# A change to a kernel

A Trainium2 kernel in raw Bass. Each change is traced through the code before it is run; then its result is given, and at the end why.

## The inputs

From the reference program:

~~~python
D_MODEL = 1024
BATCH = 1
SEQ = 1024
DEPTH = 2
HEAD_DIM = 64
ATTN_HEADS = 8
ATTN_KV_HEADS = 2
ATTN_GROUP = ATTN_HEADS // ATTN_KV_HEADS
WINDOW = 128
ATTN_BLOCK = 128
ROPE_THETA = 10000.0
RET_HEADS = 4
RET_DK = 64
RET_DV = 64
RET_CHUNK = 128
GLA_HEADS = 4
GLA_DK = 32
GLA_DV = 64
GLA_CHUNK = 64
GLA_GATE_RANK = 16
GLA_GATE_NORMALIZER = 16.0
EPS = 1e-6
ATTN_W = ATTN_HEADS * HEAD_DIM
RET_W = RET_HEADS * RET_DV
GLA_W = GLA_HEADS * GLA_DV
D_MIX = ATTN_W + RET_W + GLA_W
IN_SIZES = (
    ATTN_HEADS * HEAD_DIM, ATTN_KV_HEADS * HEAD_DIM, ATTN_KV_HEADS * HEAD_DIM, ATTN_W,
    RET_HEADS * RET_DK, RET_HEADS * RET_DK, RET_HEADS * RET_DV, RET_W,
    GLA_HEADS * GLA_DK, GLA_HEADS * GLA_DK, GLA_HEADS * GLA_DV, GLA_W,
    GLA_GATE_RANK,
)
D_IN = sum(IN_SIZES)
IN_SPLITS = [int(s) for s in np.cumsum(IN_SIZES)[:-1]]
CTX_LEN = 256
GRID_W = 64
ATTN_WIDTH = D_MODEL // 2
SGU_WIDTH = D_MODEL // 4
FOURIER_WIDTH = D_MODEL // 4
SGU_HEAD_DIM = 64
def setup_inputs(seed=0):
    out = dict(first_inputs(seed))
    for name, value in second_inputs(seed + 1).items():
        if name != "x":
            out[name + "_2"] = value
    return out
def setup_inputs(seed=0):
    import zlib
    import numpy as np
    out = dict(_drawn_inputs(seed))
    spreads = {}
    factors = {'b_mod': 2.882,
     'pre_norm_gain': 3.61,
     'post_norm_gain': 6.476,
     'attn_sinks': 8.0,
     'gla_gate_b': 8.0,
     'gla_norm_gain': 8.0,
     'g_pre_mix_2': 3.226,
     'sink_2': 64.0,
     'b_sgu_2': 39.45,
     'g_sgu_2': 63.909,
     'g_mix_2': 2.868,
     'g_post_mix_2': 2.831,
     'g_pre_ff_2': 2.906,
     'g_post_ff_2': 2.858}
    for name, (base, spread) in spreads.items():
        noise = np.random.default_rng([zlib.crc32(name.encode()), seed]).standard_normal(out[name].shape)
        drawn = base * np.exp(spread * noise) if base else spread * noise
        out[name] = __import__('jax').numpy.asarray(drawn.astype(out[name].dtype))
    for name, factor in factors.items():
        out[name] = (out[name] * factor).astype(out[name].dtype)
    return out
~~~

## The kernel

This version passes the check below. Parts that the changes do not touch are left out, as marked.

~~~python
from contextlib import ExitStack
from functools import partial
import numpy as np
import concourse.bass as bass
from concourse import mybir
F32 = mybir.dt.float32
F32R = mybir.dt.float32r
BF16 = mybir.dt.bfloat16
I32 = mybir.dt.int32
U8 = mybir.dt.uint8
ALU = mybir.AluOpType
ACT = mybir.ActivationFunctionType
AX_X = mybir.AxisListType.X
P = 128
D = 1024
KB = D // P
SEQ = 1024
W = 512
NB = SEQ // W
NT = W // P
DEPTH = 2
UNITS = DEPTH * NB
EPS = 1e-6
GQ, GK, GV, RQ, RV, RK, AK, AQ, AV, GATE1, OUT1, CH1 = 0, 1, 2, 4, 6, 8, 10, 11, 15, 16, 24, 32
ROPED = [4, 5, 8, 9, 10, 11, 12, 13, 14]
ROPE1 = len(ROPED)
GATE_RANK = 16
LEVELS = 7
ATT_SCALE = 64 ** -0.5
HEAD_PAIRS = [0, 4, 1, 5, 2, 6, 3, 7]
LOGIT_AT, DIAG_AT = 4, 6
LEVEL_AT = [8, 9, 10, 11, 12, 14, 16]
FINAL_AT = [18, 19, 20, 21, 22]
RET_AT = [23, 24, 25, 26, 27]
SCORE_AT = [30 + 2 * j for j in range(8)]
TURN_AT = [33 + 2 * j for j in range(8)]
VALUE_AT = [35 + 2 * j for j in range(7)] + [48]
ROPE_AT = [2 * c + 3 for c in ROPED]
V_AT = 34
HEAD_SUM_AT = [30, 31, 38, 39]
HEAD_ORDER = [2, 3, 0, 1]
MIX_ORDER = [6, 4, 5, 7, 0, 1, 2, 3]
CTX = 256
GRID_W = 64
TOKENS = SEQ + CTX
VEC = 3
MOD1, MOD2 = 3 * KB, 6 * KB
MODS = DEPTH * (MOD1 + MOD2)
MOD_FIRST = 2 * KB
MOD_GROUP = 4
MOD_RING = 4
V2, K2, GV2, U2, Q2, F2 = 0, 1, 2, 4, 6, 10
IN2 = 12
FF_GROUPS = 4
FF_CH = 8
FF2 = FF_GROUPS * 2 * FF_CH
CH2 = IN2 + KB + FF2
DFT = 16
A1, B1, G1, A2, B2, G2 = range(0, 48, 8)
C_A, C_B, C_G, C_GB, C_GN, C_ONE, C_SINK = 0, 8, 16, 24, 25, 26, 32
NCOL1 = 40
class Sig:
    def __init__(self, sem, per=0, start=0):
        self.sem, self.per, self.start = sem, per, start
    def after(self, it, n):
        if isinstance(it, int):
            return self.sem, self.start + it * self.per + n
        return self.sem, it * self.per + (self.start + n)
    @property
    def one(self):
        return self.sem, 1
class Chain:
    def __init__(self, eng, sem):
        self.eng, self.sem, self.base, self.n = eng, sem, 0, 0
        self.reg, self.per, self.trips = 0, 0, 1
    def enter(self, reg, trips, per):
        self.base, self.n = self.base + self.n, 0
        self.reg, self.per, self.trips = reg, per, trips
    def leave(self):
        assert self.n == self.per, (self.n, self.per)
        self.base, self.n = self.base + self.per * self.trips, 0
        self.reg, self.per, self.trips = 0, 0, 1
    def link(self, ins):
        self.n += 1
        ins.then_inc(self.sem, 1)
        value = self.base + self.n
        self.eng.wait_ge(self.sem, value if isinstance(self.reg, int) else self.reg * self.per + value)
def constants():
    f = np.float32
    c = {}
    c["ident"] = np.eye(P, dtype=f)
    c["ones"] = np.ones((P, P), f)
    half = np.arange(P) // 64
    c["vector_rows"] = (np.arange(P)[:, None] % 32 == np.arange(VEC)[None, :]).astype(f)
    c["ones64"] = (half[:, None] == half[None, :]).astype(f)
    inv_a = (10000.0 ** (-np.arange(0, 64, 2, dtype=np.float64) / 64)).astype(f)
    steps = np.arange(32, dtype=f) * f(1 / 31)
    steps[-1] = 1
    inv_r = f(1) / np.power(10000.0, steps.astype(np.float64)).astype(f)
    turned = np.where(np.arange(P) % 64 < 32, -1, 1).astype(f)
    c["inv_freq"] = np.stack([np.tile(inv_a, 4) * turned, np.tile(inv_r, 4) * turned], 1)
    i, j = np.arange(P)[:, None], np.arange(2 * P)[None, :]
    rel = i + P - j
    ok = (rel >= 0) & (rel < P)
    c["mask1"] = np.stack([np.where(ok & (j >= P), 0, -1e30), np.where(ok, 0, -1e30)], 1).astype(f)
    log_g = np.log(1.0 - 2.0 ** (-5.0 - np.arange(4)))
    idx = np.arange(P, dtype=np.float64)
    diff = idx[None, :] - idx[:, None]
    dm = np.where(diff >= 0, np.exp(log_g[:, None, None] * np.maximum(diff, 0)), 0) * 64 ** -0.5
    c["ret_mask"] = dm.transpose(1, 0, 2).astype(f)
    qd = np.exp(log_g[:, None] * (idx + 1))
    c["ret_qdecay"] = np.stack([qd[2 * n + half] for n in range(2)], 1).astype(f)
    kd = np.exp(log_g[:, None] * (P - 1 - idx)) * 64 ** -0.5
    c["ret_kdecay"] = np.repeat(kd.T, 64, axis=1).astype(f)
    c["ret_cdecay"] = np.stack([np.exp(log_g * P)[2 * n + half] for n in range(2)], 1).astype(f)
    c["gla_heads"] = (np.arange(P)[:, None] // 32 == np.arange(256)[None, :] // 64).astype(f)
    m = np.zeros((P, LEVELS, P), np.uint8)
    a = np.arange(P)
    for lv in range(LEVELS):
        s = 64 >> lv
        m[:, lv] = (a[:, None] // s % 2 == 0) & (a[None, :] // s == a[:, None] // s + 1)
    c["gla_mask"] = m
    inv = (10000.0 ** (-np.arange(16, dtype=np.float64) / 16)).astype(f)
    tok = np.arange(SEQ)
    row, column = (tok // GRID_W).astype(f), (tok % GRID_W).astype(f)
    ang = np.concatenate([inv[:, None] * row[None], inv[:, None] * column[None]])
    ang = np.tile(ang, (4, 1)).astype(np.float64)
    c["rope2"] = np.stack([np.cos(ang), np.sin(ang) * turned[:, None]], 1).astype(f)
    i, j = np.arange(P)[:, None], np.arange(3 * P)[None, :] - P
    band = np.abs(j - i) <= P
    c["mask2"] = np.stack([np.where(ok, 0, -1e30) for ok in (band & (j >= 0), band, band & (j < P))], 1).astype(f)
    w = 2 * np.pi * np.outer(np.arange(64), np.arange(64)) / 64
    two = np.kron(np.eye(2), np.ones((64, 64)))
    c["dft_dims"] = (np.concatenate([np.tile(np.cos(w), (2, 2)) * two, np.tile(np.sin(w), (2, 2)) * two], 1) / 256).astype(f)
    w = 2 * np.pi * (np.outer(np.arange(SEQ), np.arange(SEQ)) % SEQ) / SEQ
    c["dft_tokens"] = np.stack([chunked(v.astype(f)).reshape(-1, 2, P, SEQ) for v in (np.cos(w), -np.sin(w))], 1)\
        .reshape(-1, P, SEQ)
    w = 2 * np.pi * (np.outer(np.arange(CTX), np.arange(CTX)) % CTX) / CTX
    both = np.stack([2 * np.cos(w), -2 * np.sin(w)])
    c["dft_ctx"] = both.reshape(2, 2, P, CTX).transpose(2, 0, 1, 3).astype(f)
    return c
TWO_PI = 2 * np.pi
C1 = 6.28125
C2 = 0.0019350051879882812
C3 = TWO_PI - C1 - C2
MAGIC = 12582912.0
PI_IN = 3.1415925
def mod_products(nc, bank, at, cact, ring, slot):
    for k in range(KB):
        j = k % 4
        last = nc.tensor.matmul(bank[32 * j:32 * j + 32, at:at + P], cact[:, k, :], ring[:, slot, k * P:(k + 1) * P],
                                start=(k < 4), stop=(k >= 4))
    return last
def load_and_modulate(nc, t, a, sem):
    groups = MOD_FIRST // MOD_GROUP
    with ExitStack() as ctx:
        def sb(name, shape, dt=F32):
            return ctx.enter_context(nc.sbuf_tensor(name, shape, dt))
        ring = sb("first_ring", [P, MOD_FIRST, D])
        pos_f, ang, turns, arg = sb("pos_f", [P, SEQ]), sb("ang", [P, SEQ]), sb("turns", [P, SEQ]), sb("arg", [P, 4, SEQ])
        pos_i = arg[:, 3, :].bitcast(I32)
        cvec, inv, sinks = sb("cvec", [P, KB, VEC]), sb("inv", [P, 2]), sb("sinks", [P, DEPTH, 8])
        mask_f, ga_raw = sb("mask_f", [P, 2, 2 * P]), sb("ga_raw", [P, DEPTH, P])
        row = sb("first_row", [P, 2, MOD_GROUP * P])
        psR = [ctx.enter_context(nc.psum_tensor(f"psR{n}", [P, 512], F32)) for n in range(2)]
        psM = ctx.enter_context(nc.psum_tensor("psM", [P, 512], F32))
        vec_in, pos_in, bias_in, small_in = sem("vec_in"), sem("pos_in"), sem("bias_in"), sem("small_in")
        chunk_in = [sem(f"mod_chunk_in{n}") for n in range(groups)]
        cact_ready, args_ready, sines = sem("cact_ready"), sem("args_ready"), sem("sines")
        summed, row_ready, turned = sem("first_summed"), sem("first_row_ready"), sem("mod_turned_first")
        ga_high = sem("ga_high")
        block = ctx.enter_context(nc.Block())
        @block.sync
        def _(sp):
            sp.dma_start(cvec[:], a["c"]).then_inc(vec_in, 16)
            sp.dma_start(t["vector_rows"][:], a["vector_rows"]).then_inc(vec_in, 16)
            for m in range(MOD_GROUP):
                sp.dma_start(ring[:, m, :], a["w_mod"][m]).then_inc(chunk_in[0], 16)
            sp.dma_start(pos_i, a["positions"]).then_inc(pos_in, 16)
            sp.dma_start(inv[:], a["inv_freq"]).then_inc(pos_in, 16)
            for m in range(MOD_GROUP, MOD_FIRST):
                sp.dma_start(ring[:, m, :], a["w_mod"][m]).then_inc(chunk_in[m // MOD_GROUP], 16)
            for m in range(MOD_RING):
                sp.dma_start(t["mod_ring"][:, m, :], a["w_mod"][MOD_FIRST + m]).then_inc(t["mod_in"][m], 16)
            for n in range(4):
                sp.wait_ge(sines, n + 1)
                for b in range(NB):
                    sp.dma_start(t["rope_tables"][b, :, n, :], arg[:, n, b * W:(b + 1) * W]).then_inc(t["rope_saved"], 16)
            sp.wait_ge(t["rope_saved"], 16 * 4 * NB)
        @block.scalar
        def _(act):
            act.dma_start(t["x"][:, :, 0:W], a["x"][:, :, 0:W]).then_inc(t["x_in"], 16)
            for dst, name in ((t["mod_bias"], "b_mod"), (t["gains1"], "gains1")):
                act.dma_start(dst[:], a[name]).then_inc(bias_in, 16)
            for dst, name in ((sinks, "sinks1"), (mask_f, "mask1"), (ga_raw, "w1_gate")):
                act.dma_start(dst[:], a[name]).then_inc(small_in, 16)
            for name in CONSTS1:
                act.dma_start(t[name][:], a[name]).then_inc(t["const_in"], 16)
            act.dma_start(t["x"][:, :, W:], a["x"][:, :, W:]).then_inc(t["x_in"], 16)
            act.wait_ge(vec_in, 32)
            act.wait_ge(cact_ready, 1)
            nc.scalar.activation(t["cact"][:, :, 0:VEC], cvec[:], ACT.Silu).then_inc(cact_ready, 1)
            for g in range(groups):
                act.wait_ge(summed, MOD_GROUP * (g + 1))
                if g >= 2:
                    act.wait_ge(turned, g - 1)
                nc.scalar.activation(row[:, g % 2, :], psR[g % 2][:], ACT.Copy).then_inc(row_ready, 1)
            act.wait_ge(small_in, 16 * 3)
            nc.scalar.activation(t["ga_hi"][:], ga_raw[:], ACT.Copy).then_inc(ga_high, 1)
            for n in range(4):
                act.wait_ge(args_ready, n + 1)
                nc.scalar.activation(arg[:, n, :], arg[:, n, :], ACT.Sin).then_inc(sines, 1)
            act.wait_ge(t["const_in"], 16 * len(CONSTS1))
            act.wait_ge(t["x_in"], 32)
        @block.tensor
        def _(pe):
            def to_columns(g):
                pe.wait_ge(row_ready, g + 1)
                for c in range(MOD_GROUP):
                    at = VEC * (g * MOD_GROUP + c)
                    last = nc.tensor.matmul(psM[:, at:at + VEC], row[:, g % 2, c * P:(c + 1) * P], t["vector_rows"][:],
                                            start=True, stop=True)
# ... lines 223 to 272 left out
    at, cols = l * MOD1, t["cols1"]
# ... lines 274 to 277 left out
    at, cols = l * MOD1, t["cols1"]
# ... lines 279 to 281 left out
    at = DEPTH * MOD1 + l * MOD2
# ... lines 283 to 289 left out
def first_block(nc, t, a, sem):
    with ExitStack() as ctx:
        def sb(name, shape, dt=F32):
            return ctx.enter_context(nc.sbuf_tensor(name, shape, dt))
# ... lines 294 to 322 left out
        lin0, lin1 = (ctx.enter_context(nc.psum_tensor(f"lin{n}", [P, 512], F32)) for n in range(2))
        quad = ctx.enter_context(nc.psum_tensor("quad", [P, 2048], F32))
        bankE = ctx.enter_context(nc.psum_tensor("bankE", [P, 512], F32))
        bankM = ctx.enter_context(nc.psum_tensor("bankM", [P, 512], F32))
# ... lines 327 to 329 left out
        def mixed(j):
            return rq[:, j, :] if j < 2 else gv[:, :, (j - 2) * P:(j - 1) * P]
        def like(v, j):
            return v if j < 2 else v.rearrange("p (t k) -> p t k", k=P)
        def sig(name, per, start=0):
            return Sig(sem(name), per, start)
# ... lines 336 to 368 left out
        def a_col(no, k):
            return cols1[:, no // NB, C_A + k:C_A + k + 1] if no < UNITS else t["cols2"][:, 0, 0, A1 + k:A1 + k + 1]
        def b_col(no, k):
            return cols1[:, no // NB, C_B + k:C_B + k + 1] if no < UNITS else t["cols2"][:, 0, 0, B1 + k:B1 + k + 1]
        def group_of(it, s):
            return it * mod_groups + s // 4
        def mod_source(m):
            return a["w_mod"][m] if m < DEPTH * MOD1 else a["w_ada"][m - DEPTH * MOD1]
# ... lines 377 to 410 left out
        def _(pool):
# ... lines 412 to 452 left out
            def mixers(it, at):
                if at == DIAG_AT:
                    pool.wait_ge(*bsum_ready.after(it, 1))
                    distance(it, 0)
                    distance(it, 1)
                if at == DIAG_AT + 1:
                    keys(it, 0)
                if at in LEVEL_AT:
                    lv = LEVEL_AT.index(at)
                    if lv + 1 < LEVELS:
                        keys(it, lv + 1)
                    if lv + 2 <= LEVELS:
                        distance(it, lv + 2)
                    if lv == LEVELS - 1:
                        pool.wait_ge(*eb_ready.after(it, 1))
                        nc.gpsimd.tensor_tensor(qe, gq[:], eb, ALU.mult).then_inc(*qe_ready.one)
                        pool.wait_ge(*e_ready.after(it, LEVELS + 1))
                        nc.gpsimd.tensor_tensor(khat, gk[:], zed[:, LEVELS % 2], ALU.mult).then_inc(*kh_ready.one)
                if at in RET_AT[:NT]:
                    n = RET_AT.index(at)
                    if n == 0:
                        decayed_queries(it, 0)
                        decayed_queries(it, 1)
                    elif n + 1 < NT:
                        decayed_queries(it, n + 1)
                if at - 1 in SCORE_AT:
                    normalized(it, SCORE_AT.index(at - 1))
# ... lines 480 to 492 left out
        def _(act):
# ... lines 494 to 538 left out
            def gla_final(it, n):
                if n < NT:
                    act.wait_ge(*kh_done.after(it, n + 1))
                    if n >= 2:
                        act.wait_ge(*g_out.after(it, n - 1))
                    nc.scalar.activation(khT[:, n % 2, :], bankE[:, 0:P], ACT.Copy).then_inc(*kh_evac.one)
                if n:
                    m = n - 1
                    act.wait_ge(*g_out.after(it, n))
                    nc.scalar.activation(gv[:, m, :], four[2 * (m % 2) + 1][:, 0:256], ACT.Copy).then_inc(*g_evac.one)
# ... lines 549 to 569 left out
            def mixers(it, at):
                if at == LOGIT_AT - 1:
                    act.wait_ge(*ga_done.after(it, 1))
                    nc.scalar.activation(ga[:], bankE[0:GATE_RANK, :], ACT.Copy).then_inc(*ga_ready.one)
                if at == LOGIT_AT:
                    log_decay(it)
                if at == DIAG_AT + 1:
                    decay(it, 0)
                    decay(it, 1)
                if at in LEVEL_AT:
                    lv = LEVEL_AT.index(at)
                    if lv + 2 <= LEVELS:
                        decay(it, lv + 2)
                    if lv == 2:
                        nc.scalar.activation(eb, bsum[:], ACT.Exp).then_inc(*eb_ready.one)
                        nc.scalar.activation(elast[:], bsum[:, P - 1::P], ACT.Exp).then_inc(*eb_ready.one)
                if at in FINAL_AT:
                    gla_final(it, FINAL_AT.index(at))
                if at == FINAL_AT[-1] + 2:
                    act.wait_ge(*g_evac.after(it, NT))
                    head_squares(it, 0)
                if at in RET_AT[1:]:
                    m = RET_AT.index(at) - 1
                    act.wait_ge(*r_out.after(it, m + 1))
                    nc.scalar.activation(rq[:, :, m * P:(m + 1) * P], bankE[:, 0:256].rearrange("p (c n) -> p c n", n=P),
                                         ACT.Copy).then_inc(*r_evac.one)
                if at == RET_AT[-1] + 2:
                    act.wait_ge(*r_evac.after(it, NT))
                    act.wait_ge(*kh_done.after(it, NT))
                    head_squares(it, 2)
                if at in SCORE_AT:
                    exponentials(it, SCORE_AT.index(at))
                if at in HEAD_SUM_AT:
                    head_root(it, HEAD_SUM_AT.index(at))
                if at == V_AT:
                    act.wait_ge(*v_turned.after(it, 1))
                    act.wait_ge(*carried.after(it, 1))
                    nc.scalar.activation(av[:, 1:, :].rearrange("p t n -> p (t n)"), bankE[:], ACT.Copy).then_inc(*v_ready.one)
                if at in TURN_AT:
                    transposed(it, TURN_AT.index(at))
# ... lines 610 to 707 left out
        def _(dve):
# ... lines 709 to 778 left out
            def retention(it, n):
                if n < NT:
                    dve.wait_ge(*r_scores.after(it, n + 1))
                    if n >= 2:
                        dve.wait_ge(*r_out.after(it, n - 1))
                    else:
                        dve.wait_ge(*g_out.after(it, NT))
                    by_parity = scm[:, n % 2].rearrange("p (c a) i -> p a c i", a=2)
                    nc.vector.tensor_tensor(by_parity, quad[:, 0:1024].rearrange("p (a c i) -> p a c i", a=2, i=P)[:, :, 0:2, :],
                                            t["ret_mask"][:].rearrange("p (c a) i -> p a c i", a=2), ALU.mult)
                    nc.vector.tensor_tensor(kd[:, n % 2], four[2][:, 0:256], t["ret_kdecay"][:], ALU.mult).then_inc(*r_kd.one)
                if n:
                    dve.wait_ge(*r_out.after(it, n))
                    link(nc.vector.tensor_tensor(rnew[:], four[3][:, 0:256].rearrange("p (c v) -> p c v", c=2),
                                                 ones64[:].rearrange("p (o v) -> p o v", o=1).to_broadcast([P, 2, P]), ALU.mult))
                    for c in range(2):
                        last = nc.vector.scalar_tensor_tensor(rstate[:, c, :], rstate[:, c, :], t["ret_cdecay"][:, c:c + 1],
                                                              rnew[:, c, :], ALU.mult, ALU.add)
                    last.then_inc(*r_state.one)
                    dve.wait_ge(*r_state.after(it, n))
# ... lines 799 to 879 left out
            def mixers(it, at):
                if at == ROPE_AT[-1]:
                    rotate(it, ROPE1 - 1)
                if at == LOGIT_AT + 1:
                    log_sums(it)
                if at == DIAG_AT:
                    diagonal(it)
                if at == DIAG_AT + 1:
                    queries(it, 0)
                if at in LEVEL_AT:
                    lv = LEVEL_AT.index(at)
                    if lv + 1 < LEVELS:
                        queries(it, lv + 1)
                    pick(it, lv)
                if at in FINAL_AT[1:]:
                    gla_state(it, FINAL_AT.index(at) - 1)
                if at in RET_AT:
                    retention(it, RET_AT.index(at))
                if at in HEAD_SUM_AT[1::2]:
                    n = HEAD_SUM_AT.index(at)
                    head_scale(it, n - 1)
                    head_scale(it, n)
                if at in SCORE_AT:
                    maximum(it, SCORE_AT.index(at))
                if at - 1 in SCORE_AT:
                    denominator(it, SCORE_AT.index(at - 1))
                if at in TURN_AT:
                    transposed(it, TURN_AT.index(at))
                if at in VALUE_AT[1::2]:
                    attended(it, VALUE_AT.index(at) // 2)
                if at in ROPE_AT[:-1]:
                    rotate(it, ROPE_AT.index(at))
# ... lines 912 to 955 left out
        def _(pe):
            def high_products(it, c, ks=range(KB), when=None):
                if ks[0] == 0 or c in (OUT1, OUT1 + 1):
                    pe.wait_ge(*lin_free.after(it, c + 1))
                    pe.wait_ge(*w_hi.after(it, c + 1))
                for k in ks:
                    if when:
                        pe.wait_ge(*when(k))
                    for h in (h_hi, h_lo):
                        last = nc.tensor.matmul(bank[c % 2], whi[:, c % 2, k * P:(k + 1) * P], h[:, k, :],
                                                start=(k == 0 and h is h_hi), stop=False)
                last.then_inc(*hi_used.one)
            def low_products(it, c):
                pe.wait_ge(*w_split.after(it, c + 1))
                for k in range(KB):
                    last = nc.tensor.matmul(bank[c % 2], wlo[:, c % 2, k * P:(k + 1) * P], h_hi[:, k, :],
                                            start=False, stop=(k == KB - 1))
                last.then_inc(*lin_done.one)
            def token_half(it, c, half):
                if half == 0:
                    pe.wait_ge(*lin_free.after(it, c + 2))
                    pe.wait_ge(*w_hi.after(it, c + 2))
                for n, (h, w) in enumerate(((h_hi, whi), (h_lo, whi), (h_hi, wlo))):
                    if n == 2 and half == 0:
                        pe.wait_ge(*w_split.after(it, c + 2))
                    for tile in (half, half + 2):
                        for k in range(KB):
                            at = tile % 2 * 256
                            last = nc.tensor.matmul(bank[tile // 2][:, at:at + 256].rearrange("p (c n) -> p c n", n=P),
                                                    h[:, k, tile * P:(tile + 1) * P], w[:, 0:2, k * P:(k + 1) * P],
                                                    start=(k == n == 0), stop=(k == KB - 1 and n == 2))
                    if half and n:
                        last.then_inc((hi_used if n == 1 else lin_done).sem, 2)
# ... lines 989 to 1005 left out
                        if k == KB - 1 and n:
                            last.then_inc(*(hi_used if n == 1 else lin_done).one)
                    if k < KB - 1:
                        last.then_inc(*h_used.one)
            def gate_rank(it):
                l = it // NB
                for k in range(KB):
                    at = slice(k * GATE_RANK, (k + 1) * GATE_RANK)
                    for n, (w, h) in enumerate(((t["ga_hi"], h_hi), (t["ga_hi"], h_lo), (t["ga_lo"], h_hi))):
                        last = nc.tensor.matmul(bankE[0:GATE_RANK, :], w[:, l, at], h[:, k, :],
                                                start=(k == 0 and n == 0), stop=(k == KB - 1 and n == 2))
                last.then_inc(*ga_done.one)
            def x_summed(no):
                pe.wait_ge(*x_add.after(no, KB - 1))
                nc.tensor.matmul(four[0], ones[:], x_total, start=True, stop=True).then_inc(*x_sum.one)
            def y_summed(it):
                pe.wait_ge(*y_add.after(it, KB - 1))
                nc.tensor.matmul(four[1], ones[:], y_total, start=True, stop=True).then_inc(*y_sum.one)
            def level(it, lv):
                pe.wait_ge(*lk_ready.after(it, lv + 1))
                pe.wait_ge(*lq_ready.after(it, lv + 1))
                pe.wait_ge(*g_picked.after(it, lv + 1))
                for n in range(NT):
                    for h in range(4):
                        rows = slice(32 * h, 32 * h + 32)
                        last = nc.tensor.matmul(four[h][:, n * P:n * P + 64], lk[rows, lv % 2, n * P:(n + 1) * P],
                                                lq[rows, lv % 2, n * 64:(n + 1) * 64], start=True, stop=True)
                last.then_inc(*g_scored.one)
            def diagonal(it):
                pe.wait_ge(*sig_ready.after(it, 1))
                if it:
                    pe.wait_ge(*y_rstd.after(it - 1, 1))
                for n in range(NT):
                    part = slice(n * P, (n + 1) * P)
                    for h in range(4):
                        rows = slice(32 * h, 32 * h + 32)
                        last = nc.tensor.matmul(four[h][:, part], gk[rows, part], gq[rows, part], start=True, stop=True)
                last.then_inc(*g_scored.one)
            def gla_final(it, n):
                if n < NT:
                    if n == 0:
                        pe.wait_ge(*kh_ready.after(it, 1))
                        pe.wait_ge(*ga_ready.after(it, 1))
                    else:
                        pe.wait_ge(*kh_evac.after(it, n))
                    nc.tensor.transpose(bankE[:, 0:P], khat[:, n * P:(n + 1) * P], ident[:]).then_inc(*kh_done.one)
                if n:
                    m = n - 1
                    pe.wait_ge(*kh_evac.after(it, m + 1))
                    if m == 0:
                        pe.wait_ge(*qe_ready.after(it, 1))
                        pe.wait_ge(*g_picked.after(it, LEVELS + 1))
                    else:
                        pe.wait_ge(*g_state.after(it, m))
                    if m >= 2:
                        pe.wait_ge(*g_evac.after(it, m - 1))
                    out = four[2 * (m % 2) + 1]
                    nc.tensor.matmul(four[2 * (m % 2)][:, 0:256], khT[:, m % 2, :], gv[:, m, :], start=True, stop=True)
                    for c in range(2):
                        both = slice(c * P, (c + 1) * P)
                        nc.tensor.matmul(out[:, both], gstate[:, both], qe[:, m * P:(m + 1) * P],
                                         start=True, stop=False, skip_group_check=True)
                        for h in (2 * c, 2 * c + 1):
                            half = slice(64 * (h % 2), 64 * (h % 2) + 64)
                            last = nc.tensor.matmul(out[half, both], gv[:, m, 64 * h:64 * h + 64], gsc[:, NT * h + m, :],
                                                    start=False, stop=(h % 2 == 1), skip_group_check=True)
                    last.then_inc(*g_out.one)
            def retention(it, n):
                if n < NT:
                    part = slice(n * P, (n + 1) * P)
                    if n:
                        pe.wait_ge(*r_kd.after(it, n))
                    else:
                        pe.wait_ge(*rope_done.after(it, 4))
                        pe.wait_ge(*g_state.after(it, NT))
                        pe.wait_ge(*g_evac.after(it, NT))
                    for c in range(2):
                        for a_ in range(2):
                            half = slice(64 * a_, 64 * a_ + 64)
                            nc.tensor.matmul(four[a_][:, c * P:(c + 1) * P], rk[half, c, part], rq[half, c, part],
                                             start=True, stop=True)
                    for c in range(2):
                        last = nc.tensor.transpose(four[2][:, c * P:(c + 1) * P], rk[:, c, part], ident[:])
                    last.then_inc(*r_scores.one)
                if n:
                    m = n - 1
                    pe.wait_ge(*r_kd.after(it, m + 1))
                    pe.wait_ge(*r_qd.after(it, m + 1))
                    if m:
                        pe.wait_ge(*r_state.after(it, m))
                        pe.wait_ge(*r_evac.after(it, m))
                    else:
                        pe.wait_ge(*kh_evac.after(it, NT))
                    for c in range(2):
                        both = slice(c * P, (c + 1) * P)
                        nc.tensor.matmul(four[3][:, both], kd[:, m % 2, both], rv[:, m, both], start=True, stop=True)
                    for c in range(2):
                        both = slice(c * P, (c + 1) * P)
                        nc.tensor.matmul(bankE[:, both], rstate[:, c, :], qd[:, m % 2, c, :],
                                         start=True, stop=False, skip_group_check=True)
                        for h in (2 * c, 2 * c + 1):
                            half = slice(64 * (h % 2), 64 * (h % 2) + 64)
                            last = nc.tensor.matmul(bankE[half, both], rv[:, m, 64 * h:64 * h + 64], scm[:, m % 2, h, :],
                                                    start=False, stop=(h % 2 == 1), skip_group_check=True)
                    last.then_inc(*r_out.one)
            def head_sum(it, n):
                pe.wait_ge(*head_sq_ready.after(it, n + 1))
                if n in (0, 2):
                    pe.wait_ge(*mod_out.after(it * mod_groups + HEAD_SUM_AT[n] // 8, 1))
                else:
                    pe.wait_ge(*head_log.after(it, n))
                nc.tensor.matmul(bankM[:], ones64[:], head_sq[HEAD_ORDER[n]], start=True, stop=True).then_inc(*head_summed.one)
            def score(it, j):
                n, pair = j // 2, j % 2
                if j == 0:
                    pe.wait_ge(*r_kd.after(it, NT))
                    pe.wait_ge(*rope_done.after(it, 7))
                elif j == 1:
                    pe.wait_ge(*rope_done.after(it, ROPE1))
                if j:
                    pe.wait_ge(*exp_done.after(it, j))
                for i in range(2):
                    for kv in range(2):
                        half = slice(64 * kv, 64 * kv + 64)
                        last = nc.tensor.matmul(four[kv][:, i * 256:i * 256 + 256], aq[half, 2 * pair + i, n * P:(n + 1) * P],
                                                ak[half, n * P:n * P + 2 * P], start=True, stop=True)
                last.then_inc(*s_ready.one)
            def turn_probs(it, j):
                pe.wait_ge(*pn_ready.after(it, j + 1))
                if j:
                    pe.wait_ge(*pt_evac_a.after(it, j))
                    pe.wait_ge(*pt_evac_d.after(it, j))
                else:
                    pe.wait_ge(*r_state.after(it, NT))
                for kb in range(2):
                    for g in range(4):
                        last = nc.tensor.transpose(four[2 + kb][:, g * P:(g + 1) * P], probs[j % 2][:, g, kb * P:(kb + 1) * P],
                                                   ident[:])
                last.then_inc(*pt_done.one)
            def values(it, j):
                n, pair = j // 2, j % 2
                pe.wait_ge(*pt_evac_a.after(it, j + 1))
                pe.wait_ge(*pt_evac_d.after(it, j + 1))
                if j == 0:
                    pe.wait_ge(*v_ready.after(it, 1))
                if n and pair == 0:
                    pe.wait_ge(*ao_done.after(it, n))
                for kb in range(2):
                    for kv in range(2):
                        half = slice(64 * kv, 64 * kv + 64)
                        last = nc.tensor.matmul(bankE[half, 256 * pair:256 * pair + 256], av[:, n + kb, half],
                                                probsT[j % 2][:, kb, 256 * kv:256 * kv + 256], start=(kb == 0), stop=(kb == 1))
                last.then_inc(*pv_done.one)
            def turn_values(it):
                pe.wait_ge(*v_raw.after(it, 1))
                pe.wait_ge(*r_evac.after(it, NT))
                for n in range(NT):
                    last = nc.tensor.transpose(bankE[:, n * P:(n + 1) * P], turn[:, 1, n * P:(n + 1) * P], ident[:])
                last.then_inc(*v_turned.one)
            def mod_step(it, s):
                g = group_of(it, s)
                if s % 4 < 2:
                    if s % 4 == 0 and g:
                        pe.wait_ge(*mod_out.after(g - 1, 1))
                        for n in (1, 3):
                            if s == HEAD_SUM_AT[n] // 2 + 1:
                                pe.wait_ge(*head_log.after(it, n + 1))
                    for c in (2 * (s % 4), 2 * (s % 4) + 1):
                        pe.wait_ge(mod_in[c], 16 * (g + 1))
                        mod_products(nc, bankM, c * P, cact, mod_ring, c).then_inc(*mod_summed.one)
                elif s % 4 == 2:
                    pe.wait_ge(*mod_row_ready.after(g, 1))
                    for c in range(MOD_GROUP):
                        last = nc.tensor.matmul(bankM[:, VEC * c:VEC * c + VEC], mod_row[:, c * P:(c + 1) * P], t["vector_rows"][:],
                                                start=True, stop=True)
                    last.then_inc(*mod_turned.one)
            def mixers(it, at):
                if at == 2:
                    gate_rank(it)
                if at == LOGIT_AT:
                    pe.wait_ge(*ga_ready.after(it, 1))
                    nc.tensor.matmul(four[0], t["gate_w"][:, it // NB, :], ga[:], start=True, stop=True).then_inc(*logit_done.one)
                if at == DIAG_AT:
                    diagonal(it)
                if at in LEVEL_AT:
                    level(it, LEVEL_AT.index(at))
                if at in FINAL_AT:
                    gla_final(it, FINAL_AT.index(at))
                if at in RET_AT:
                    retention(it, RET_AT.index(at))
                if at in HEAD_SUM_AT:
                    head_sum(it, HEAD_SUM_AT.index(at))
                if at == V_AT:
                    turn_values(it)
                if at in SCORE_AT:
                    score(it, SCORE_AT.index(at))
                if at in TURN_AT:
                    turn_probs(it, TURN_AT.index(at))
                if at in VALUE_AT:
                    values(it, VALUE_AT.index(at))
            x_summed(0)
            for it in range(UNITS):
                for s in range(OUT1):
                    mod_step(it, s)
                    mixers(it, 2 * s)
                    if s in (GV, RV):
                        token_half(it, s, 0)
                    elif s in (GV + 1, RV + 1):
                        token_half(it, s - 1, 1)
                    else:
                        high_products(it, s, when=(lambda k: h_ready.after(it, k + 1)) if s == 0 else None)
                        if it and s == 0:
                            y_summed(it - 1)
                        mixers(it, 2 * s + 1)
                        low_products(it, s)
                mod_step(it, OUT1)
                mixers(it, 2 * OUT1)
                for c in range(2):
                    pe.wait_ge(*lin_free.after(it, OUT1 + c + 1))
                    pe.wait_ge(*w_split.after(it, OUT1 + c + 1))
                    out_products(it, c, MIX_ORDER[:4])
                mod_step(it, OUT1 + 1)
                for c in range(2):
                    out_products(it, c, MIX_ORDER[4:])
                for k in range(2, KB):
                    mod_step(it, OUT1 + k)
                    if k == 5:
                        x_summed(it + 1)
                    if k < KB - 1:
                        high_products(it, OUT1 + k)
                        low_products(it, OUT1 + k)
                    else:
                        last_products(it, OUT1 + k)
            y_summed(UNITS - 1)
class Rows:
    def __init__(self, l, b):
        self.l, self.b, self.context = l, b, b == NB
        self.w = CTX if self.context else W
        self.tiles = self.w // P
        self.latent_it = NB * l + b
        self.v = 1 if self.context else 0
        self.cols = slice(SEQ, TOKENS) if self.context else slice(b * W, b * W + W)
        self.in_no = (NB + 1) * l + IN_ROWS[l].index(b)
        self.gate_no = self.in_no - l if not (l and self.context) else None
        self.ff_no = (NB + 1) * l + FF_ROWS[l].index(b) if b in FF_ROWS[l] else None
        self.in_at = S1_AT[l] + sum(2 if (l and r == NB) else IN2 for r in IN_ROWS[l][:IN_ROWS[l].index(b)])
RAW2 = 4
class Norm:
    def __init__(self, rows, no, gain=None, shift=None, after=None):
        self.rows, self.no, self.gain, self.shift = rows, no, gain, shift
        self.after = after
IN_ROWS, MERGE_ROWS, FF_ROWS = [[0, NB, 1], [NB, 0, 1]], [[0, 1, NB], [0, 1]], [[0, NB, 1], [0, 1]]
S1_AT, DFT_AT, WO_AT, FF_AT = [], [], [], []
_at = 0
for _l in range(DEPTH):
    _n = NB + 1 if _l == 0 else NB
    S1_AT.append(_at)
    _at += NB * IN2 + (IN2 if _l == 0 else 2)
    DFT_AT.append(_at)
    _at += DFT
    WO_AT.append(_at)
    _at += _n * KB
    FF_AT.append(_at)
    _at += _n * FF2
CHUNKS2 = _at
LATENT_STEPS = SEQ // P * 4
STEPS2 = [LATENT_STEPS + CTX // P * 4, LATENT_STEPS]
STEP_AT = [0, STEPS2[0]]
DIM_POINT, DFT_POINT = IN2, IN2 + 2
MERGE_POINT = DFT_POINT + DFT
MIX_SQUARES = [4, 5, 6, 7, 0, 1, 2, 3]
MIX_OF = [0, 0, 0, 0, 1, 1, 2, 2]
def second_block(nc, t, a, sems, out):
    sem = sems
    with ExitStack() as ctx:
        def sb(name, shape, dt=F32):
            return ctx.enter_context(nc.sbuf_tensor(name, shape, dt))
        x, whi, wlo, cols2 = t["x"], t["whi"], t["wlo"], t["cols2"]
        late_raw = sb("late_raw", [P, 2, D])
        raw_chunk = [(t["wraw"], late_raw)[n // 2][:, n % 2, 0:D] for n in range(RAW2)]
        xc = sb("xc", [P, KB, CTX])
        h_hi, h_lo = t["h_hi"], t["h_lo"]
        y, tmp, rstd = sb("y", [P, KB, W]), sb("tmp2", [P, 8, W]), sb("rstd2", [P, W])
        staged = sb("staged", [P, KB, W])
        ALL_KEYS = CTX + SEQ + 2 * P
        KEYS = 3 * P + CTX
        keys = sb("keys", [P, ALL_KEYS])
        vx, vc = sb("vx", [P, SEQ // P + 2, P]), sb("vc", [P, CTX // P, P])
        nmax, sink_arg, esum, esink, rden = (sb(n, [P, 2, 2]) for n in ("nmax2", "sink_arg2", "esum2", "esink2", "rden2"))
        maxima = sb("mx2", [P, 2, 4])
        mx, far = maxima[:, :, 0:2], maxima[:, :, 2:4]
        ms = sb("ms", [P, 16])
        mask, dims = sb("mask_band", [P, 3, 3 * P], BF16), sb("dims", [P, 256])
        w_s, b_s = sb("w_s", [P, DEPTH, 4, P]), sb("b_s", [P, DEPTH, 2, P])
        g_s, g_m, neg_sink = sb("g_s", [P, DEPTH, 2]), sb("g_m", [P, DEPTH, KB]), sb("neg_sink", [P, DEPTH, 8])
        with ExitStack() as mixers:
            q, u, f = (mixers.enter_context(nc.sbuf_tensor(n, [P, c, TOKENS], F32))
                       for n, c in (("q", 4), ("u", 2), ("f", 2)))
        a_hi, a_lo = sb("a_hi", [P, FF_CH, W], F32R), sb("a_lo", [P, FF_CH, W], F32R)
        table, gvn = y[:, 0:2, :], y[:, 2:4, :].rearrange("p a (n c) -> p (a n) c", c=256)
        dft_ctx = y[:, 4:6, :].rearrange("p a (k n) -> p a k n", k=2)
        staged_flat = staged[:].rearrange("p a n -> p (a n)")
        probs = [staged_flat[:, 2 * KEYS * n:2 * KEYS * (n + 1)].rearrange("p (v k) -> p v k", v=2) for n in range(2)]
        probsT = staged_flat[:, 4 * KEYS:6 * KEYS].rearrange("p (v k) -> p v k", v=2)
        mask_f = tmp[:, 0:3, 0:3 * P]
        lin = ctx.enter_context(nc.psum_tensor("lin2", [P, 1024], F32))
        scores = ctx.enter_context(nc.psum_tensor("scores2", [P, 3 * 512], F32))
        bankT = ctx.enter_context(nc.psum_tensor("bankT2", [P, 1024], F32))
        bankO = ctx.enter_context(nc.psum_tensor("bankO2", [P, 512], F32))
        bank = [lin[:, 512 * n:512 * n + 512] for n in range(2)]
        turnT = [bankT[:, 512 * n:512 * n + 512] for n in range(2)]
        def residual(p, k):
            return xc[:, k, :] if p.context else x[:, k, p.cols]
        def mixed(p, j):
            return (q[:, j, p.cols] if j < 4 else u[:, j - 4, p.cols] if j < 6 else f[:, j - 6, p.cols])
        def column(p, at):
            return cols2[:, p.l, p.v, at:at + 1]
        before = DEPTH * NB * CH1
        chunk_in = [Sig(t["raw_in"][n].sem if n < 2 else sem(f"c_late_in{n}"), 16 // RAW2,
                        (before // 2 * 16 if n < 2 else 0) + 16 - 16 // RAW2 * n) for n in range(RAW2)]
        w_hi, w_split = (Sig(t[n].sem, 1, before) for n in ("w_hi", "w_split"))
        lin_done, lin_free, hi_used = (Sig(t[n].sem, 1, before) for n in ("lin_done", "lin_free", "hi_used"))
        EVACUATED = 3
        def sig(name, per, start=0):
            return Sig(sem("c_" + name), per, start)
        consts_in, consts_ready, table_in = sig("consts_in", 0), sig("consts_ready", 0), sig("table_in", 16)
        norms = {n: {s: sig(f"{n}_{s}", per) for s, per in
                     (("sq", KB), ("add", KB - sums), ("sum", sums), ("rstd", sums), ("scaled", KB), ("hi", KB), ("ready", KB))}
                 for n, sums in (("pre", 1), ("mix", 3), ("post", 1))}
        mix_log = sig("mix_log", 3)
        updated = sig("updated", KB)
        rope_raw, rope_done = sig("rope_raw", 5), sig("rope_done", 5)
        rope_turned = [sig(f"rope_turned{n}", 0) for n in range(2)]
        gv_in, gv_ms, gv_rs, gv_ready = sig("gv_in", 4), sig("gv_ms", 1), sig("gv_rs", 1), sig("gv_ready", 1)
        v_turned, v_ready = sig("v_turned", 1), sig("v_ready", 1)
        h_used = sig("h_used", KB - 1)
        sgu_mm, sgu_done = sig("sgu_mm", 1), sig("sgu_done", 1)
        NDIM = [TOKENS // P, SEQ // P]
        dim_mm, dim_hi, dim_ready = sig("dim_mm", TOKENS // P), sig("dim_hi", TOKENS // P), sig("dim_ready", SEQ // P)
        ctx_dft, ctx_dft_done = sig("ctx_dft", 0), sig("ctx_dft_done", 0)
        s_ready, nm_ready, exp_done, pt_done, pt_evac_a, pt_evac_d, pv_done = (Sig(v.sem, 1, 8 * UNITS) for v in t["attention"])
        s_far, pn_ready, ao_done = sig("s_far", 1), sig("pn_ready", 1), sig("ao_done", 1)
        a_sq = sig("a_sq", FF_CH)
        a_hi_ready, a_ready = sig("a_hi_ready", FF_CH), sig("a_ready", FF_CH, 2)
        saved = sig("saved", 0)
        wait_seat = sem("c_wait_seat")
        dve_chain, act_chain = t["dve_chain"], t["act_chain"]
        block = ctx.enter_context(nc.Block())
        def rows_in(l, order):
            return [Rows(l, b) for b in order[l]]
        def pre_mix(l, b):
            p = Rows(l, b)
            return Norm(p, p.in_no - 1 + 3 * l, A1, B1, post_ff(l - 1, b) if l else None)
        def pre_ff(l, b):
            p = Rows(l, b)
            return Norm(p, p.ff_no + 2 + 3 * l, A2, B2, post_mix(l, b))
        def mix(l, b):
            return Norm(Rows(l, b), 3 * l + b)
        def post_mix(l, b):
            return Norm(Rows(l, b), 2 * 3 * l + b, G1)
        def post_ff(l, b):
            p = Rows(l, b)
            return Norm(p, 2 * 3 * l + len(FF_ROWS[l]) + FF_ROWS[l].index(b), G2)
        def sources(n, kind, k):
            p = n.rows
            return mixed(p, k) if kind == "mix" else residual(p, k)
        def scaled_at(n, kind, k):
            p = n.rows
            if kind == "mix":
                return mixed(p, k)
            return tmp[:, 2 + k % 2, 0:p.w] if p.context and p.l else staged[:, k, 0:p.w]
        def slots(*at):
            return [tmp[:, k, :] for k in at]
        S1_SUMS, FF_SUMS, NEXT_SUMS = (slots(0), tmp[:, 1, :]), (slots(6), tmp[:, 7, :]), (slots(4), tmp[:, 5, :])
        LAST_SUMS = [y[:, 6, :]], y[:, 7, :]
        MIX_SUMS, POST_SUMS = (slots(4, 5, 6), tmp[:, 7, :]), (slots(0), tmp[:, 1, :])
        def pre_sums(n):
            p = n.rows
            if n.shift == B2 or (p.l and p.context):
                return FF_SUMS
            return (NEXT_SUMS if p.l else S1_SUMS) if p.b != 1 else LAST_SUMS
        def part_of(kind, k):
            return (MIX_OF[k], k in (0, 4, 6)) if kind == "mix" else (0, k == 0)
        def adds_before(kind, k):
            order = MIX_SQUARES if kind == "mix" else list(range(KB))
            return sum(not part_of(kind, j)[1] for j in order[:order.index(k)])
        def squares_before(kind, k):
            return MIX_SQUARES.index(k) if kind == "mix" else k
        MIX_ADDS = [5, 1, 2]
        def step_of(l, i):
            return (i // 4, i % 4) if i < LATENT_STEPS else (SEQ // P + (i - LATENT_STEPS) // 4, (i - LATENT_STEPS) % 4)
        def blocks_of(tile):
            return (3, 2) if tile < SEQ // P else (1, 1)
        def score_cols(tile, kv):
            if tile < SEQ // P:
                return scores[:, P + KEYS * kv:P + KEYS * (kv + 1)]
            return scores[:, 512 * kv:512 * kv + CTX]
        def local_scores(kv):
            return scores[:, P:4 * P] if kv == 0 else scores[:, 1024:1024 + 3 * P]
        def both_scores(tile):
            if tile < SEQ // P:
                return scores[:, P:P + 2 * KEYS].rearrange("p (v k) -> p v k", v=2)
            return scores[:, 0:1024].rearrange("p (v k) -> p v k", v=2)[:, :, 0:CTX]
        def steps_done(l, i):
            return STEP_AT[l] + min(max(i, 0), STEPS2[l])
        def token_cols(tile):
            return slice(tile * P, (tile + 1) * P)
        def gate_slot(p):
            return 11 if p.b == 1 else 10
        def ropes_of(p):
            return {} if p.context else {K2: 0, **{Q2 + r: 1 + r for r in range(4)}}
# ... lines 1417 to 1424 left out
        def squares_at(first, s):
            return {0: (0, 1), 1: (2, 3), 2: (4, 5), 3: (6, 7)}.get(s - first, ())
# ... lines 1427 to 1445 left out
        def merge_at(l, b):
            return WO_AT[l] + MERGE_ROWS[l].index(b) * KB
        def ff_at(l, b):
            return FF_AT[l] + FF_ROWS[l].index(b) * FF2
        def merge_point(l, b, k):
            return MERGE_POINT + MERGE_ROWS[l].index(b) * KB + k
        def merge_squares(k):
            return {1: MIX_SQUARES[0:2], 2: MIX_SQUARES[2:4], 4: MIX_SQUARES[4:8]}.get(k, ())
# ... lines 1454 to 2162 left out
            def high_products(g, s, p, parts, ks=range(KB), when=None, between=None):
                if ks[0] == 0:
                    pe.wait_ge(*lin_free.after(g, 1))
                    pe.wait_ge(*w_hi.after(g, 1))
                for k in ks:
                    if when:
                        pe.wait_ge(*when(k))
                    if between and k == KB // 2:
                        between()
                    for h in parts:
                        last = nc.tensor.matmul(bank[s][:, 0:p.w], whi[:, s, k * P:(k + 1) * P], h[:, k, 0:p.w],
                                                start=(k == 0 and h is parts[0]), stop=False)
                if ks[-1] == KB - 1:
                    last.then_inc(*hi_used.one)
            def low_products(g, s, p, parts):
                pe.wait_ge(*w_split.after(g, 1))
                for k in range(KB):
                    last = nc.tensor.matmul(bank[s][:, 0:p.w], wlo[:, s, k * P:(k + 1) * P], parts[0][:, k, 0:p.w],
                                            start=False, stop=(k == KB - 1))
                last.then_inc(*lin_done.one)
# ... lines 2183 to 2280 left out
            def token_half(g, p, half, low, between=None):
                if half == 0 and not low:
                    pe.wait_ge(*lin_free.after(g, 2))
                    pe.wait_ge(*w_hi.after(g, 2))
                if half == 0 and low:
                    pe.wait_ge(*w_split.after(g, 2))
                for h, w in (((h_hi, wlo),) if low else ((h_hi, whi), (h_lo, whi))):
                    if between and h is h_lo:
                        between()
                    for tile in range(half, p.tiles, 2):
                        for k in range(KB):
                            at = tile % 2 * 256
                            last = nc.tensor.matmul(bank[tile // 2][:, at:at + 256].rearrange("p (c n) -> p c n", n=P),
                                                    h[:, k, tile * P:(tile + 1) * P], w[:, 0:2, k * P:(k + 1) * P],
                                                    start=(k == 0 and h is h_hi and not low), stop=(k == KB - 1 and low))
                if half:
                    last.then_inc((lin_done if low else hi_used).sem, 2)
            def turn_values(p):
                pe.wait_ge(*lin_free.after(p.in_at + V2, EVACUATED))
                for n in range(p.tiles):
                    tile = slice(n * P, (n + 1) * P)
                    last = nc.tensor.transpose(bankO[:, tile], tmp[:, 7, tile], ident[:])
                last.then_inc(*v_turned.one)
# ... lines 2304 to 2533 left out
def program(nc, a, out):
    with ExitStack() as ctx:
        def sem(name):
            return ctx.enter_context(nc.semaphore(name))
        def sb(name, shape, dt=F32):
            return ctx.enter_context(nc.sbuf_tensor(name, shape, dt))
# ... lines 2540 to 2549 left out
        t["rope_tables"] = nc.dram_tensor("rope_tables", (NB, P, 4, W), F32, kind="Internal").ap()
        with ExitStack() as first:
            def sb1(name, shape, dt=F32):
                return first.enter_context(nc.sbuf_tensor(name, shape, dt))
# ... lines 2554 to 2566 left out
def columns(v):
    return np.moveaxis(v.reshape(*v.shape[:-1], -1, P), -1, 0)
def kernel(**inp):
# ... lines 2570 to 2585 left out
    gn = np.tile(inp["gla_norm_gain"], (1, 2))
# ... lines 2587 to 2613 left out
    aps = {k: nc.dram_tensor(f"in_{k}", v.shape, mybir.dt.from_np(v.dtype), kind="ExternalInput").ap() for k, v in a.items()}
    out = nc.dram_tensor("out", (P, KB, SEQ), F32, kind="ExternalOutput").ap()
# ... lines 2616 to 2620 left out
~~~

## The check

Each version is built for the chip and then run in the instruction-level simulator with its race detector on. The run must end, and the outputs must be finite and agree with the reference within bounds. A version can fail by a data race, a semaphore race, a deadlock, NaN or inf, wrong values, a read of memory that it has not written, or a refusal by the build. The simulator fills memory that was never written with NaN and refuses most reads of bytes that still belong to an earlier tile.

## Change 1, to the kernel above

~~~diff
--- before.py
+++ after.py
@@ -29,7 +29,7 @@
 ATT_SCALE = 64 ** -0.5
 HEAD_PAIRS = [0, 4, 1, 5, 2, 6, 3, 7]
 LOGIT_AT, DIAG_AT = 4, 6
-LEVEL_AT = [8, 9, 10, 11, 12, 14, 16]
+LEVEL_AT = [9, 10, 11, 12, 14, 16, 17]
 FINAL_AT = [18, 19, 20, 21, 22]
 RET_AT = [23, 24, 25, 26, 27]
 SCORE_AT = [30 + 2 * j for j in range(8)]
@@ -1193,7 +1193,7 @@
                     gla_final(it, FINAL_AT.index(at))
                 if at in RET_AT:
                     retention(it, RET_AT.index(at))
-                if at in HEAD_SUM_AT:
+                if at in HEAD_SUM_AT[::2]:
                     head_sum(it, HEAD_SUM_AT.index(at))
                 if at == V_AT:
                     turn_values(it)
@@ -1206,18 +1206,22 @@
             x_summed(0)
             for it in range(UNITS):
                 for s in range(OUT1):
-                    mod_step(it, s)
                     mixers(it, 2 * s)
                     if s in (GV, RV):
                         token_half(it, s, 0)
+                        mod_step(it, s)
                     elif s in (GV + 1, RV + 1):
                         token_half(it, s - 1, 1)
+                        mod_step(it, s)
                     else:
                         high_products(it, s, when=(lambda k: h_ready.after(it, k + 1)) if s == 0 else None)
                         if it and s == 0:
                             y_summed(it - 1)
+                        mod_step(it, s)
                         mixers(it, 2 * s + 1)
                         low_products(it, s)
+                        if 2 * s + 1 in HEAD_SUM_AT:
+                            head_sum(it, HEAD_SUM_AT.index(2 * s + 1))
                 mod_step(it, OUT1)
                 mixers(it, 2 * OUT1)
                 for c in range(2):
~~~

### Trace

1. The hunks, in order.
   - `LEVEL_AT` changes from 8, 9, 10, 11, 12, 14, 16 to 9, 10, 11, 12, 14, 16, 17. It touches PE level products in `quad`, slots `lv % 2` of `lk` and `lq`, and `g_scored`, `g_picked`, `e_ready`, `eb_ready`, `kh_ready`.
   - PE `mixers` calls `head_sum` only for `HEAD_SUM_AT[::2]`, which is 30 and 38.
   - The PE step loop moves `mod_step(it, s)` behind `high_products` or `token_half`. It issues `head_sum` 1 and 3 behind `low_products`. Both use `bankM`.

2. Does every level still run on PE? Odd points exist only in the `else` arm, so points 5, 7, 13 and 15 are missing (s = 2, 3, 6, 7). The new list has odd points 9 (s=4), 11 (s=5) and 17 (s=8), all in that arm. Points 12 and 14 are even, and `mixers(it, 2 * s)` reaches them at s = 6 and 7. Seven calls remain.

3. Can a level wait for something behind it?
   - Level 0 at 9 needs `lk_ready` 1, `lq_ready` 1 and `g_picked` 1. Their sources are `keys(it, 0)` and `queries(it, 0)` at 7 and the DVE diagonal at 6.
   - Level 3 at 12 needs count 4. Keys and queries 3 come at `LEVEL_AT[2]` = 11, and pick 2 comes at 11.
   - Level 6 at 17 needs keys 6, queries 6 and pick 5, all at 16. PE issued level 5 at 16 before it, so pick 5 can finish. The pair 16, 17 has the same shape as 10, 11.

4. Do the last level and `FINAL_AT` still meet? Pool makes `qe` and `khat` at 17. It waits for `eb_ready`, issued by ACT at 11, and for `e_ready` 8, whose `decay(it, 7)` ACT issues at lv=5, point 16. PE `gla_final(it, 0)` at 18 waits `kh_ready`. The overwrite of `four[0]` at 19 sits behind `pe.wait_ge(*g_picked.after(it, LEVELS + 1))`, count 8, which pick 6 gives at 17. The order of `quad` is held by that line.

5. Does the later `head_sum` overwrite `bankM` or get overwritten?
   - At s=15, `head_sum(it, 0)` at 30 waits `mod_out` of group 30 // 8 = 3. That group's turn was issued at s=14, so it is behind PE already.
   - `mod_step(it, 15)` has 15 % 4 = 3 and does nothing. Then comes `low_products`, then `head_sum(it, 1)`, waiting `head_sq_ready` 2 and `head_log` 1.
   - At s=16, `mod_step` waits `mod_out` of group 3, and 31 // 2 + 1 = 16 adds `head_log` 2. At s=20, 39 // 2 + 1 = 20 adds `head_log` 4. `mod_step(it, 19)` is empty too. The bank stays guarded.
   - Each head sum is issued once: 0 and 2 in `mixers`, 1 and 3 by `2 * s + 1 in HEAD_SUM_AT`.

6. Can point 39 close a cycle? DVE there starts with `head_scale`, and ACT with `head_root`; both now depend on a product behind PE's `turn_probs(it, 3)`, `values(it, 2)` and `low_products(it, 19)`.
   - `turn_probs(it, 3)` needs `pn_ready` 4, from Pool at 37, and evacuations of turn 2, at 37.
   - `values(it, 2)` needs evacuation 3, also at 37, and `ao_done` 1, from `attended` at 37.
   - `low_products(it, 19)` needs `w_split` 20. Who issues it, and whether before point 39, is left out. The two-slot `wlo` permits preparing it a step ahead. At 31 the same question stands for `w_split` 16. No printed line closes it, and none shows a cycle.

7. Can the moved `mod_step` block on work that waits for it?
   - At s=5, `mixers(it, 10)` needs results of point 9. At s=9, point 18 needs `kh_ready` from 17. At s=13, retention 3 needs `r_evac` 2, from ACT at 25. At s=17, score 2 needs `exp_done` 2, issued at 32.
   - At turning steps, s=10 needs `kh_evac` 2 and `g_state` 1, both from 19; s=18 needs `exp_done` 3, from 34.
   - So no wait in `mixers(it, 2 * s)` asks for work of the same step behind a mod copy. The `w_hi` and `lin_free` waits are satisfied by work whose place beside the mod copy is left out.

8. Do the group counts hold across steps? At s=0 of a later unit, `mod_step` still waits `mod_out` of g-1. At s=22 the turn of group 5 precedes `mod_step(it, OUT1)`, group 6. The number and order of `mod_summed` and `mod_turned` increments are unchanged. Only their place among other products moves. `token_half(it, s, 0)` uses `bank`, not `bankM`, so a turn placed behind it at s=2 or 6 shares no bank with it.

9. Does reordering disturb accumulation? The Trainium skill's PSUM page says `first_mm` clears bits over the bank and quadrants it writes. The mod products open in `bankM` and the open `lin` group lies in another bank, so inserting them between `high_products` and `low_products` clears nothing of the `lin` sum.

10. Weighing. The riskiest new access is the write of `bankM` by the delayed `head_sum(it, 1)`, and the overwrite by group 4 is closed by `pe.wait_ge(*head_log.after(it, n + 1))`. What remains is a possible hang through the unprinted placement of weight splits or mod copies. The printed order gives no cycle, so the forecast is that it passes.

Verdict before the run: it passes the check (chance of passing: 73 in 100).

### Result

The version passed the check.

## Why change 1 passed

A near version deadlocked:

~~~text
DeadlockException: Deadlock detected!
simulate(): machine quiescent with 47 timeline(s) still parked — deadlock:
  core 0 I-1163: parked on SemWait { wait: SyncWait { sync_type: semaphore, id: 158, ant_name: Some("g_scored"), wait_mode: sem_ge_imm, wait_value: Some(6), wait_reg: None }, receive_overhead_ns: 35 }
  core 0 I-2015: parked on SemWait { wait: SyncWait { sync_type: semaphore, id: 160, ant_name: Some("z_ready"), wait_mode: sem_ge_imm, wait_value: Some(8), wait_reg: None }, receive_overhead_ns: 8 }
[cut]
~~~

From that version to this one:

~~~diff
--- before.py
+++ after.py
@@ -30,5 +30,5 @@
 HEAD_PAIRS = [0, 4, 1, 5, 2, 6, 3, 7]
 LOGIT_AT, DIAG_AT = 4, 6
-LEVEL_AT = [9, 10, 11, 12, 13, 14, 16]
+LEVEL_AT = [9, 10, 11, 12, 14, 16, 17]
 FINAL_AT = [18, 19, 20, 21, 22]
 RET_AT = [23, 24, 25, 26, 27]
~~~

The change moves every GLA level to a later point, levels 0, 2 and 6 to odd ones, and PE does not run every odd point. Its loop calls `mixers(it, 2 * s + 1)` only in the `else` arm. With `GV` 2 and `RV` 6, s = 2, 3, 6 and 7 take the `token_half` arms, so points 5, 7, 13 and 15 do not exist on PE. The line that keeps the version right is `LEVEL_AT = [9, 10, 11, 12, 14, 16, 17]`: 9, 11 and 17 belong to s = 4, 5 and 8, and the even points always run.

The near version placed level 4 at 13. PE skipped it. The diagonal and levels 0 to 3 raise `g_scored` to 5. Level 5 at 14 then waits `g_picked` 6, which only the pick of level 4 can supply, and that pick needs the sixth score. The message's first wait is `g_scored` with `wait_value: Some(6)`, exactly that missing increment. It does not name the engine. The `z_ready` wait for 8 is likely downstream, as its code is not printed.

The rule comes from the code: a point in a shared schedule must be reached by every engine with a part in it.

On a chip. No chip run of this version is shown, and a pass in the simulator leaves that open.

The trace in hindsight. The forecast was right. Step 2 decided it, listing the missing points 5, 7, 13 and 15 and placing all seven levels outside them. Recounting confirms `g_picked` 8 at point 17, `head_log` 2 and 4 at s = 16 and 20, and `w_split` 20 as the wait in `low_products(it, 19)`. Step 6 left the placement of the weight splits open and step 7 the placement of `w_hi` and `lin_free` work beside the mod copies; both rested on left-out lines. The pass settles both doubts for the simulated program: no cycle arises from the delayed `head_sum` or `mod_step`.

To carry over. When a schedule list shared by several engines is moved to new points, check each engine's loop for points that an arm skips, and count the producer's increments against the first wait after such a point.
